# A change to a kernel

A Trainium2 kernel in raw Bass. Each change is traced through the code before it is run; then its result is given, and at the end why.

## The inputs

From the reference program:

~~~python
D_MODEL = 2048
BATCH = 1
SEQ = 256
DEPTH = 1
DEC_BATCH = 8
DEC_SEQ = 1
PAST_LEN = 1024
PAGE_SIZE = 128
H_R = 4
DK_R = 256
DV_R = 256
W_R = H_R * DV_R
CHUNK = 128
ROPE_BASE = 10000.0
GN_EPS = 1e-6
H_F = 8
D_F = 128
W_F = H_F * D_F
Q_BLOCK = 128
D_FF = -(-8 * D_MODEL // (3 * 256)) * 256
D_PLE = 256
LN_EPS = 1e-5
ALPHA = (2.0 * DEPTH) ** 0.25
BETA = (8.0 * DEPTH) ** -0.25
IN_SIZES = (H_R * DK_R, H_R * DK_R, H_R * DV_R, H_R * DV_R, W_F, W_F, W_F, H_F, D_MODEL, D_MODEL)
N_IN = sum(IN_SIZES)
kernel_name = 'hybrid_retention_fox_decoder_step'
~~~

The reference program's inputs, by name, type and shape:

~~~text
x_prompt: float32 [1, 256, 2048]
x_sample: float32 [8, 1, 2048]
state_ret: float32 [1, 8, 4, 256, 256]
cache_k: float32 [1, 80, 128, 8, 128]
cache_v: float32 [1, 80, 128, 8, 128]
cache_logf: float32 [1, 80, 128, 8]
page_table: int32 [8, 8]
p_prompt: float32 [1, 1, 256, 256]
p_sample: float32 [1, 8, 1, 256]
ln_emb_g: float32 [2048]
ln_emb_b: float32 [2048]
w_in: float32 [1, 2048, 11272]
b_f: float32 [1, 8]
gn_g: float32 [1, 4, 256]
w_ret_proj: float32 [1, 1024, 2048]
w_fox_proj: float32 [1, 1024, 2048]
w_out: float32 [1, 2048, 2048]
ln1_g: float32 [1, 2048]
ln1_b: float32 [1, 2048]
w1: float32 [1, 2048, 5632]
w3: float32 [1, 2048, 5632]
w2: float32 [1, 5632, 2048]
w_pg: float32 [1, 2048, 2048]
w_pe: float32 [1, 256, 2048]
ln2_g: float32 [1, 2048]
ln2_b: float32 [1, 2048]
~~~

## The kernel

This version passes the check below. Parts that the changes do not touch are left out, as marked.

~~~python
from contextlib import ExitStack
import numpy as np
import concourse.bass as bass
from concourse import mybir
F32 = mybir.dt.float32
F32R = mybir.dt.float32r
I32 = mybir.dt.int32
ALU = mybir.AluOpType
ACT = mybir.ActivationFunctionType
AX = mybir.AxisListType
ds = bass.ds
P = 128
RING = 4
AHEAD = 3
PAGES = 4
# ... lines 16 to 27 left out
VALUE_AT = (27, 31, 35, 39)
# ... lines 29 to 31 left out
def due(c, at):
    return STARTS.index(c - at) if c - at in STARTS else None
# ... lines 34 to 36 left out
def shape_constants(SEQ, DEC, PAST, H_R):
# ... lines 38 to 52 left out
    parts = {
        "ident": np.eye(P), "eps": np.tile([[1e-5, 1e-6]], (P, 1)), "le": le, "ones": ones, "gt": gt,
# ... lines 55 to 58 left out
    at, where = 0, {}
# ... lines 60 to 64 left out
    def __init__(self, src, rhs, kt0, n_kt, acc, first, last, ready=None):
        self.src, self.rhs, self.kt0, self.n_kt = src, rhs, kt0, n_kt
        self.acc, self.first, self.last, self.ready = acc, first, last, ready
class Phase:
# ... lines 69 to 72 left out
        self.per = [sum(c.first for c in chunks if c.acc == a) for a in (0, 1)]
# ... lines 74 to 76 left out
    def number(self, it, j):
        return it * len(self.chunks) + (self.chunk0 + j)
    def group(self, it, j):
        acc = self.chunks[j].acc
        before = sum(c.first for c in self.chunks[:j + 1] if c.acc == acc) - 1
# ... lines 82 to 84 left out
class Chain:
    def __init__(self, eng, sem):
        self.eng, self.sem, self.base, self.n = eng, sem, 0, 0
    def step(self, ins):
        self.n += 1
        ins.then_inc(self.sem, 1)
        self.eng.wait_ge(self.sem, self.base + self.n)
    def enter(self, it, per):
        self.start, self.per = self.base + self.n, per
# ... lines 94 to 99 left out
def layer_kernel(nc, a, where, gammas, dims):
    D, SEQ, DEC, NPG, NPOOL, H_R, H_F, D_FF = (dims[k] for k in ("D", "SEQ", "DEC", "NPG", "NPOOL", "H_R", "H_F", "D_FF"))
    T = SEQ + DEC
    DT = D // P
# ... lines 104 to 109 left out
    with ctx:
# ... lines 111 to 114 left out
        made = {}
        def place(name, shape, dt, at=None):
            size = int(np.prod(shape[1:])) * 4
            if at is None:
                at, top[0] = top[0], (top[0] + size + 31) // 32 * 32
            assert at % 32 == 0 and at + size <= slab_bytes, (name, at, size)
            made[name] = (at, size)
            return nc.alloc_sbuf_tensor_at(name, shape, dt, offset=base + at)
        def after(name):
            return (made[name][0] + made[name][1] + 31) // 32 * 32
# ... lines 125 to 129 left out
        orT_hi = place("orT_hi", [P, 8, T], F32R)
# ... lines 131 to 138 left out
        page = place("page", [P, PAGES, 1024], F32)
# ... lines 140 to 147 left out
        stateT = place("stateT", [P, H_R, 2, 256], F32, at=(made["cst"][0] + where["mask"][0] * 4 + 31) // 32 * 32)
# ... lines 149 to 151 left out
        pT_hi = place("pT_hi", [P, 2, T], F32R)
# ... lines 153 to 177 left out
        ptab = place("ptab", [1, DEC * NPG], I32)
        ptabP = place("ptabP", [DEC * NPG, 1], I32)
        stat = place("stat", [P, 64], F32)
        small = place("small", [P, 4, 64], F32)
        softs = place("softs", [P, 24], F32)
        def const(name, rows=P):
            at, n = where[name]
            return cst[0:rows, at:at + n]
        ident = const("ident")
# ... lines 187 to 219 left out
        assert after("vr8") <= made["page"][0]
        mix_hi = place("mix_hi", [P, DT, T], F32R, at=made["stateS"][0])
        mix_lo = place("mix_lo", [P, DT, T], F32R, at=after("mix_hi"))
        usum = place("usum", [P, 2, T], F32, at=after("mix_lo"))
        assert after("usum") <= made["cst"][0]
        uT = place("uT", [P, DT, T], F32, at=region)
        side = place("side", [P, DT, T], F32, at=after("uT"))
        assert after("side") <= made["stateS"][0]
        x1_hi = place("x1_hi", [P, DT, T], F32R, at=made["orT_hi"][0])
        x1_lo = place("x1_lo", [P, DT, T], F32R, at=after("x1_hi"))
        assert after("x1_lo") <= region
        scr = made["hT_hi"][0]
        lnsq = place("lnsq", [P, 2, 4, T], F32, at=scr)
        rstd = place("rstd", [P, T], F32, at=after("lnsq"))
        sgt = place("sgt", [P, 2, T], F32, at=after("rstd"))
        gact = place("gact", [P, 2, T], F32, at=after("sgt"))
        stF = place("stF", [P, 2, 2, 2, 256], F32, at=after("gact"))
        vbc = place("vbc", [P, H_R, 256], F32, at=after("stF"))
# ... lines 238 to 249 stand in the diff
        acc = [ctx.enter_context(nc.psum_tensor(f"acc{i}", [P, 2, 512], F32)) for i in range(2)]
        X = ctx.enter_context(nc.psum_tensor("X", [P, 4, 512], F32))
        q_rows = nc.dram_tensor("q_rows", [DEC, 1024], F32, kind="Internal").ap()
        v_rows = nc.dram_tensor("v_rows", [DEC, 1024], F32, kind="Internal").ap()
        def sem(name):
            return ctx.enter_context(nc.semaphore(name))
        raw_in = [sem(f"raw_in{i}") for i in range(RING)]
        st_in = [sem(f"st_in{i}") for i in range(2)]
        st_stored = [sem(f"st_stored{i}") for i in range(2)]
        x_in = [sem(f"x_in{i}") for i in range(5)]
        page_in = [sem(f"page_in{i}") for i in range(PAGES)]
        names = """hi_made lo_made multiplied act_step dve_step ident_in cst_in parrows_in wff_in bf_in ptab_in p_in
          cst_par xn_made xn_act_made xn_scale xs_var x_std xT_ps lf_made wff_hi wff_made side_ps h_made h_hi h_lo ln_std lsg_abs lsg_ln logf_made
          p_hi p_made past_in past_made decay_ps f_evac f_q_sb q_stored f_ktok_ps f_ktok_sb f_score_ps f_score_sb f_exp
          f_prob f_probT_ps f_probT_sb f_vtok_ps f_vtok_sb f_o_ps f_o_hi f_o_lo f_store_k f_store_v f_decay lfd_made
          snew_ps snew_made bias_made r_evac r_rope r_kd_ps r_ps1 r_kd_sb r_st_sb r_v_ps r_v_sb r_o_ps r_o_sb r_s_ps
          r_s_sb r_sum_ps r_cen r_sq r_std r_y r_hi r_lo r_store_s r_store_v q_in page_used sc_made
          soft_ps dg_made sm_made ex_made es_made probT_made pv_ps ov_made vb_in st_scaled
# ... lines 268 to 274 stand in the diff
        def piece(w, col, kt0, n_kt):
            def src(it):
                return w[kt0 * P:(kt0 + n_kt) * P, ds(col(it), NC)].rearrange("(t p) n -> p t n", p=P)
# ... lines 278 to 286 left out
        RQ, RK, RV, RG, FQ, FK, FV, FF = (1024 * i for i in range(8))
        GR = FF + H_F
        GF = GR + D
# ... lines 290 to 293 left out
        def heads(order, per, ready=None):
# ... lines 295 to 300 left out
        phKV = Phase(plan, 2, heads([FK, FV], 512))
# ... lines 302 to 329 left out
        def _(sp):
            sp.dma_start(xtok[0:DEC, 2, :], a["x_sample"]).then_inc(x_in[4], 16)
            for t in range(2):
                for half in range(2):
                    cols = slice(half * 1024, half * 1024 + 1024)
                    sp.dma_start(xtok[:, t, cols], a["x_prompt"][t * P:(t + 1) * P, cols]).then_inc(x_in[t * 2 + half], 16)
            sp.wait_ge(x_in[2], 16)
            def load(ph, it, j):
                c, n = ph.chunks[j], ph.number(it, j)
                src = c.src(it)
                sp.wait_ge(S["lo_made"], n + 1)
                sp.sem_inc(S["sp_step"], 1)
                sp.dma_start(raw[:, j % RING, 0:c.n_kt, :], src).then_inc(raw_in[j % RING], 16)
# ... lines 343 to 346 left out
            for j in range(len(phQ.chunks)):
                load(phQ, 0, j)
                if j == RING - 1:
                    sp.dma_start(wff[:, :, :], a["w_in"][:, FF:FF + H_F].rearrange("(t p) n -> p t n", p=P)).then_inc(S["wff_in"], 16)
                    sp.dma_start(ptok[:, 0:2, :], a["p_prompt"].rearrange("(t p) d -> p t d", p=P)).then_inc(S["p_in"], 16)
                    sp.dma_start(ptok[0:DEC, 2, :], a["p_sample"]).then_inc(S["p_in"], 16)
                    sp.dma_start(bf[:, :], a["b_f"].rearrange("(o n) -> o n", o=1).partition_broadcast(P)).then_inc(S["bf_in"], 16)
                    sp.dma_start(cst[:, n_first:n_const], a["shape_constants"][:, n_first:n_const]).then_inc(S["cst_in"], 16)
            for ph in (phKV, phR, phG):
# ... lines 356 to 367 left out
            for j in range(len(phLast.chunks)):
                load(phLast, 0, j)
            for i in range(8):
# ... lines 371 to 378 stand in the diff
            return it * n_body + (c0 + j // RING + 1)
        def split_hi(act, ph, it, j):
            n, s, k = ph.number(it, j), j % RING, ph.n_kt(j)
            act.wait_ge(raw_in[s], slot_uses(ph, it, j) * 16)
            act.wait_ge(S["multiplied"], n + 1)
            nc.scalar.activation(whi[:, s, 0:k, :], raw[:, s, 0:k, :], ACT.Copy).then_inc(S["hi_made"], 1)
        def split_lo(dve, ph, it, j):
            n, s, k = ph.number(it, j), j % RING, ph.n_kt(j)
            dve.wait_ge(S["hi_made"], n + 1)
            nc.vector.tensor_tensor(wlo[:, s, 0:k, :], raw[:, s, 0:k, :], whi[:, s, 0:k, :].bitcast(F32),
                                    ALU.subtract).then_inc(S["lo_made"], 1)
        def group_done(eng, ph, it, j):
            eng.wait_ge(S["multiplied"], ph.number(it, j) + (RING + 1))
        def side_ahead(split, eng, j):
            if j < len(phPE.chunks):
                split(eng, phPE, 0, j)
            else:
                split(eng, phP, 0, j - len(phPE.chunks))
# ... lines 397 to 399 left out
        def _(pe):
            mm, tr = nc.tensor.matmul, nc.tensor.transpose
            pe.wait_ge(S["ident_in"], 16)
            pe.wait_ge(S["parrows_in"], 16 * 7)
            tr(X[:, 0, 0:104], prow[0:104, :], ident[0:104, 0:104]).then_inc(S["cst_par"], 1)
            def h_tiles(k0, k1):
                for k in range(k0, k1):
# ... lines 407 to 416 left out
                    tr(X[:, b, SEQ:T], xtok[0:DEC, 2, k * P:(k + 1) * P], ident[0:DEC, 0:DEC]).then_inc(S["xT_ps"], 1)
# ... lines 418 to 437 left out
            def multiply(ph, it, j):
                c, n, s = ph.chunks[j], ph.number(it, j), j % RING
                xh, xl = c.rhs
                if c.first:
                    pe.wait_ge(free[c.acc], ph.group(it, j) + 1)
# ... lines 443 to 777 left out
            def token_rows(q, t, k0, n_k):
                n, b = (P, P, DEC)[t], (q * 3 + t) % 4
                if q * 3 + t >= 4:
                    pe.wait_ge(S["tok_made"], q * 3 + t - 3)
                for k in range(k0, k0 + n_k):
                    last = tr(X[0:n, b, k * P:(k + 1) * P], uT[:, q * 4 + k, t * P:t * P + n], ident)
                last.then_inc(S["tok_ps"], 1)
# ... lines 785 to 794 left out
            pe.wait_ge(S["u_made"], 9)
            pe.wait_ge(S["tok_made"], 12)
            for t in range(3):
# ... lines 798 to 827 stand in the diff
            link = Chain(act, S["act_step"])
            act.dma_start(cst[:, 0:n_first], a["shape_constants"][:, 0:n_first]).then_inc(S["ident_in"], 16)
            for n, name in enumerate(("ln_emb_g", "ln_emb_b", "ln1_g", "ln1_b", "ln2_g", "ln2_b")):
# ... lines 831 to 833 left out
            eps_ln, eps_gn = const("eps")[:, 0:1], const("eps")[:, 1:2]
            act.wait_ge(x_in[4], 16)
            xs, rest = xtok[0:DEC, 2, :], h32[0:DEC, 0:8, :].rearrange("p k t -> p (k t)")[:, 0:D]
            link.step(A(rest, xs, ACT.Copy, accum_out=stat[0:DEC, 50:51]))
            link.step(A(stat[0:DEC, 51:52], stat[0:DEC, 50:51], ACT.Copy, scale=-1.0 / D))
            link.step(A(rest, xs, ACT.Square, bias=stat[0:DEC, 51:52], accum_out=stat[0:DEC, 52:53]))
            A(stat[0:DEC, 42:43], stat[0:DEC, 52:53], ACT.Sqrt, bias=eps_ln[0:DEC, :], scale=1.0 / D).then_inc(S["xs_var"], 1)
            act.wait_ge(S["ln_std"], 1)
            A(stat[:, 40:41], stat[:, 33:34], ACT.Sqrt, bias=eps_ln).then_inc(S["x_std"], 1)
            act.wait_ge(S["xn_scale"], 1)
            for q in range(4):
                if q == 2:
                    act.wait_ge(S["ln_std"], 2)
                    A(stat[:, 41:42], stat[:, 35:36], ACT.Sqrt, bias=eps_ln).then_inc(S["x_std"], 1)
                A(xtok[:, 0, q * 512:(q + 1) * 512], xtok[:, 0, q * 512:(q + 1) * 512], ACT.Identity, bias=stat[:, 48:49], scale=stat[:, 44:45])\
                    .then_inc(S["xn_act_made"], 1)
            for k in range(DT):
# ... lines 851 to 853 left out
                A(hT_hi[:, k, :], h32[:, k, :], ACT.Copy).then_inc(S["h_hi"], 1)
            act.wait_ge(S["wff_in"], 16)
            A(wff_hi[:, :, :], wff[:, :, :], ACT.Copy).then_inc(S["wff_hi"], 1)
            def side_hi():
                act.wait_ge(S["side_ps"], 2)
                A(pT_hi[:, :, :], X[:, 2:4, 0:T], ACT.Copy).then_inc(S["p_hi"], 1)
            def forget_logs():
                act.wait_ge(S["lsg_abs"], 1)
                link.step(A(stat[:, 0:16], stat[:, 0:16], ACT.Exp, scale=-1.0))
                link.step(A(small[0:8, 3, 0:8], small[0:8, 3, 0:8], ACT.Exp, scale=-1.0))
                A(stat[:, 0:16], stat[:, 0:16], ACT.Ln, bias=1.0)
                A(small[0:8, 3, 0:8], small[0:8, 3, 0:8], ACT.Ln, bias=1.0).then_inc(S["lsg_ln"], 1)
            def fox_values(it):
# ... lines 867 to 869 left out
                A(vtok[:, :, :], X[:, 0:2, :], ACT.Copy).then_inc(S["f_vtok_sb"], 1)
                A(vs8[:, :], X[0:DEC, 2, :], ACT.Copy).then_inc(S["f_vtok_sb"], 1)
            def fox_result(it):
# ... lines 873 to 879 stand in the diff
                    A(scx[:, :, :], scx[:, :, :], ACT.Exp).then_inc(S["ex_made"], 1)
            for j in range(len(phQ.chunks)):
                split_hi(act, phQ, 0, j + AHEAD)
# ... lines 883 to 886 left out
                if phQ.chunks[j].last:
                    group_done(act, phQ, 0, j)
                    i0, ac = j // 4 * 2, phQ.chunks[j].acc
                    A(qT8[:, i0:i0 + 2, :], acc2(ac), ACT.Copy, scale=QS).then_inc(free[ac], 1)
                    act.wait_ge(free[ac], phQ.group(0, j) + 2)
                    A(qS[:, i0:i0 + 2, :], qT8[:, i0:i0 + 2, SEQ:T], ACT.Copy).then_inc(S["f_evac"], 1)
            for it in range(phKV.iters):
                for j in range(len(phKV.chunks)):
                    split_hi(act, phKV, it, j + AHEAD)
                    if phKV.chunks[j].last:
                        dst, src_s, i0 = ((kT4, kS, 0), (kT4, kS, 2), (vT4, vS, 0), (vT4, vS, 2))[j // 4]
                        group_done(act, phKV, it, j)
                        ac = phKV.chunks[j].acc
                        A(dst[:, i0:i0 + 2, :], acc2(ac), ACT.Copy).then_inc(free[ac], 1)
                        act.wait_ge(free[ac], phKV.group(it, j) + 2)
                        A(src_s[:, it * 4 + i0:it * 4 + i0 + 2, :], dst[:, i0:i0 + 2, SEQ:T], ACT.Copy).then_inc(S["f_evac"], 1)
                    if it == 0 and j == 0:
                        act.wait_ge(S["f_ktok_ps"], 1)
                        A(q8[:, :, :], X[0:DEC, 2:4, :], ACT.Copy).then_inc(S["f_q_sb"], 1)
# ... lines 906 to 909 left out
                    if j == 9:
# ... lines 911 to 913 left out
                        A(ktok[:, :, :], X[:, 0:2, :], ACT.Copy).then_inc(S["f_ktok_sb"], 1)
                        A(ks8[:, :], X[0:DEC, 2, :], ACT.Copy).then_inc(S["f_ktok_sb"], 1)
# ... lines 916 to 922 left out
                    if j == 14:
                        act.wait_ge(S["f_probT_ps"], it + 1)
                        A(probT4[:, :, :], X[:, :, 0:3 * P], ACT.Copy).then_inc(S["f_probT_sb"], 1)
                    sample_step(phKV.number(it, j))
            def ret_result(it, i):
                act.wait_ge(S["r_y"], it * 2 + i + 1)
                k = (it * 2 + i) * 2
                A(orT_hi[:, k:k + 2, 0:SEQ], oR[:, i, :, :], ACT.Copy).then_inc(S["r_hi"], 1)
            for it in range(phR.iters):
                for j in range(len(phR.chunks)):
# ... lines 933 to 942 left out
                    if phR.chunks[j].last and j >= 16:
# ... lines 944 to 946 left out
                        if g < 2:
                            A(rv2[:, g, :, :], acc2(ac), ACT.Copy).then_inc(free[ac], 1)
                            act.wait_ge(free[ac], phR.group(it, j) + 2)
                            A(rvS[:, it * 2 + g, :, :], rv2[:, g, :, SEQ:T], ACT.Copy)
                        else:
# ... lines 952 to 955 left out
                            A(sgS[:, it * 2 + g - 2, :, :], sg2[:, g - 2, :, SEQ:T], ACT.Copy).then_inc(S["r_evac"], 1)
# ... lines 957 to 970 left out
                    if j == 24:
# ... lines 972 to 976 left out
                        A(vtok2[:, :, :, :].rearrange("p h t c -> p h (t c)"), X[:, 1:3, :], ACT.Copy).then_inc(S["r_v_sb"], 1)
                        A(vr8[:, :], X[0:DEC, 0, :], ACT.Copy).then_inc(S["r_v_sb"], 1)
                    if j == 25:
# ... lines 980 to 982 left out
                        A(oR[:, :, :, :].rearrange("p h e t -> p h (e t)"), X[:, 1:3, :], ACT.Copy).then_inc(S["r_o_sb"], 1)
# ... lines 984 to 999 left out
            for it in range(phG.iters):
                for j in range(len(phG.chunks)):
# ... lines 1002 to 1012 left out
                    if c == LAST_STATE + 5:
                        act.wait_ge(S["own_ps"], 4)
                        A(small[:, 2, 0:32], X[:, 1, 0:32], ACT.Sqrt, bias=eps_gn, scale=1.0 / 256.0).then_inc(S["t_std"], 1)
                    if c == LAST_STATE + 7:
                        act.wait_ge(S["t_or"], 1)
                        A(orT_hi[:, :, SEQ:T], orS[:, :, :, :].rearrange("p h e b -> p (h e) b"), ACT.Copy).then_inc(S["t_hi"], 1)
            for j in range(len(phYR.chunks)):
                split_hi(act, phYR, 0, j + AHEAD)
                sample_step(phYR.number(0, j))
                if j == 11:
                    act.wait_ge(S["t_of"], 1)
                    A(ofT_hi[:, :, SEQ:T], small[:, 0, :].rearrange("p (h b) -> p h b", h=H_F), ACT.Copy).then_inc(S["t_hi"], 1)
            act.wait_ge(S["st_ps"], DEC + 1)
            with act.Fori(0, phYF.iters) as it:
                for j in range(len(phYF.chunks)):
                    split_hi(act, phYF, it, j + AHEAD)
                    if phYF.chunks[j].last:
                        act.wait_ge(S["mix_made"], it * 2 + (j // 2 + 1))
                        k = it * 4 + j // 2 * 2
                        A(mix_hi[:, ds(k, 2), :], gate[:, ds(k, 2), 0, :], ACT.Copy).then_inc(S["mix_hi_made"], 1)
# ... lines 1033 to 1035 left out
            def square(q):
# ... lines 1037 to 1039 left out
                A(lnsq[:, q % 2, :, :], uT[:, q * 4:q * 4 + 4, :], ACT.Square).then_inc(S["sq_made"], 1)
            def deviation():
                act.wait_ge(S["lnv_ps"], 4)
                A(rstd[:, :], X[:, 1, 0:T], ACT.Sqrt, bias=eps_ln, scale=1.0 / D).then_inc(S["lnstd_made"], 1)
# ... lines 1044 to 1048 left out
            def side_out(j):
                group_done(act, phPE, 0, j)
                ac = phPE.chunks[j].acc
                A(side[:, j * 2:j * 2 + 2, :], acc2(ac), ACT.Copy).then_inc(free[ac], 1)
# ... lines 1053 to 1063 left out
            for q in range(4):
# ... lines 1065 to 1070 left out
                for k in range(q * 4, q * 4 + 4):
# ... lines 1072 to 1075 left out
                    A(x1_hi[:, k, :], uT[:, k, :], ACT.Copy).then_inc(S["x1_hi_made"], 1)
# ... lines 1077 to 1084 left out
            def state_scale(it, half):
                act.wait_ge(st_in[half], it * 16 + (16 * DEC // 2 + 16))
                for i in range(2):
                    st = stF[:, half, i, :, :].rearrange("p d e -> p (d e)")
                    last = A(st, st, ACT.Copy, scale=gammas[half * 2 + i])
                last.then_inc(S["st_scaled"], 1)
            for half, (ups, down) in enumerate(ffn):
                for pair0, up in ups:
                    g0 = pair0 - half * HF2 // 2
                    with act.Fori(0, up.iters) as it:
                        for j in range(len(up.chunks)):
# ... lines 1096 to 1102 left out
                            if j == 7:
                                act.wait_ge(S["g_made"], it + (pair0 + 1))
                                A(g_hi[:, ds(it * 2 + g0 * 2, 2), :], gact[:, :, :], ACT.Copy).then_inc(S["g_hi_made"], 1)
                with act.Fori(0, down.iters) as it:
                    for j in range(len(down.chunks)):
# ... lines 1108 to 1119 stand in the diff
            link = Chain(dve, S["dve_step"])
            for name, n in CREDIT.items():
                dve.sem_inc(S[name], n)
            def stats(t, half):
# ... lines 1124 to 1127 left out
            def norm_scale(t, n):
                link.step(V.reciprocal(stat[0:n, 44 + t:45 + t], stat[0:n, 40 + t:41 + t]))
            def normalise(q):
                cols = slice(q * 512, (q + 1) * 512)
                V.tensor_scalar(xtok[:, 1, cols], xtok[:, 1, cols], stat[:, 34:35], stat[:, 45:46], ALU.subtract, ALU.mult).then_inc(S["xn_made"], 1)
                V.tensor_scalar(xtok[0:DEC, 2, cols], xtok[0:DEC, 2, cols], stat[0:DEC, 51:52], stat[0:DEC, 46:47], ALU.add, ALU.mult)\
                    .then_inc(S["xn_made"], 1)
            def h_rows(k0, k1):
                for k in range(k0, k1):
                    dve.wait_ge(S["xT_ps"], k + 1)
                    V.tensor_scalar(h32[:, k, :], X[:, k % 4, 0:T], par[:, k:k + 1], par[:, 16 + k:17 + k], ALU.mult, ALU.add)\
# ... lines 1139 to 1141 left out
            V.bn_aggr(stat[:, 32:34], small[:, 0, 0:24]).then_inc(S["ln_std"], 1)
# ... lines 1143 to 1148 left out
            V.bn_aggr(stat[:, 34:36], small[:, 1, 0:24]).then_inc(S["ln_std"], 1)
# ... lines 1150 to 1169 left out
            V.tensor_tensor(wff_lo[:, :, :], wff[:, :, :], wff_hi[:, :, :].bitcast(F32), ALU.subtract).then_inc(S["wff_made"], 1)
            def side_lo():
# ... lines 1172 to 1174 left out
                V.tensor_tensor(pT_lo[:, :, :], X[:, 2:4, 0:T], pT_hi[:, :, :].bitcast(F32), ALU.subtract).then_inc(S["p_made"], 1)
# ... lines 1176 to 1188 left out
            def forget_made():
# ... lines 1190 to 1192 left out
                V.tensor_tensor(logf_tok[:, :, :].rearrange("p t h -> p (t h)"), zt, stat[:, 0:16], ALU.subtract).then_inc(S["logf_made"], 1)
                V.tensor_tensor(logfS[:, :], zs, small[0:8, 3, 0:8], ALU.subtract).then_inc(S["logf_made"], 1)
                dve.wait_ge(S["logf_made"], 2)
                dve.wait_ge(S["h_lo"], DT)
            def fox_result(it):
                dve.wait_ge(S["f_o_hi"], it + 1)
                V.tensor_tensor(ofT_lo[:, it * 4:it * 4 + 4, 0:SEQ], X[:, 0:2, :].rearrange("p b (i t) -> p (b i) t", i=2),
                                ofT_hi[:, it * 4:it * 4 + 4, 0:SEQ].bitcast(F32), ALU.subtract).then_inc(S["f_o_lo"], 1)
            def sample_step(c):
                for p, at in enumerate(KEY_AT):
                    m = due(c, at)
                    if m is not None:
# ... lines 1205 to 1208 left out
                        dve.wait_ge(page_in[n % 2], (n // 2 + 1) * 16)
# ... lines 1210 to 1215 left out
                if m is not None:
                    if m == 0:
                        dve.wait_ge(S["bias_made"], 1)
                    dve.wait_ge(S["page_used"], HEADS + (m + 1) * NPG * H_F)
# ... lines 1220 to 1223 left out
                    V.tensor_reduce(mx1[:, :], scx[:, 0:NPG, :].rearrange("s p h -> s h p"), axis=AX.X, op=ALU.max).then_inc(S["sc_made"], 1)
# ... lines 1225 to 1380 left out
            def own_norm():
# ... lines 1382 to 1384 left out
                for e in range(2):
                    ins = V.tensor_tensor(orS[:, :, e, :], orS[:, :, e, :], rec, ALU.mult)
# ... lines 1387 to 1462 left out
            with dve.Fori(0, phO.iters) as it:
                link.enter(it, 8)
                for j in range(len(phO.chunks)):
                    split_lo(dve, phO, it, j + AHEAD)
                    if phO.chunks[j].last:
# ... lines 1468 to 1475 left out
                        ins = V.tensor_tensor(usum[:, :, :], usum[:, :, :], u, ALU.add)
# ... lines 1477 to 1482 left out
            def norm(g0):
# ... lines 1484 to 1487 left out
                for q in range(4):
                    u = uT[:, q * 4:q * 4 + 4, :]
                    V.tensor_tensor(u, u, sgt[:, 0:1, :].broadcast_to([P, 4, T]), ALU.subtract).then_inc(S["cen_made"], 1)
# ... lines 1491 to 1496 left out
                for q in range(4):
                    u = uT[:, q * 4:q * 4 + 4, :]
                    V.tensor_tensor(u, u, rstd[:, :].unsqueeze(1).broadcast_to([P, 4, T]), ALU.mult).then_inc(S["scaled"], 1)
# ... lines 1500 to 1505 left out
                    for k in range(q * 4, q * 4 + 2):
                        dve.wait_ge(S["x1_hi_made"], k + 1)
                        V.tensor_tensor(x1_lo[:, k, :], uT[:, k, :], x1_hi[:, k, :].bitcast(F32), ALU.subtract).then_inc(S["x1_lo_made"], 1)
            norm(32)
            with dve.Fori(0, phP.iters) as it:
                link.enter(it, 8)
                for j in range(len(phP.chunks)):
                    split_lo(dve, phP, it, j + AHEAD)
                    if phP.chunks[j].last:
# ... lines 1515 to 1518 left out
                        V.scalar_tensor_tensor(out=u, in0=u, scalar=ALPHA, in1=sgt[:, :, :], op0=ALU.mult, op1=ALU.add).then_inc(S["r_res"], 1)
                link.leave(phP.iters)
            def down_step(ph, it, j, last_half):
# ... lines 1522 to 1524 left out
                V.tensor_tensor(u, u, acc2(n), ALU.add).then_inc(free[n], 1)
# ... lines 1526 to 1539 left out
            for half, (ups, down) in enumerate(ffn):
                for pair0, up in ups:
                    g0 = pair0 - half * HF2 // 2
                    with dve.Fori(0, up.iters) as it:
                        link.enter(it, 1)
                        for j in range(len(up.chunks)):
# ... lines 1546 to 1548 left out
                            if j == 7:
# ... lines 1550 to 1556 left out
                                V.tensor_tensor(g_lo[:, ds(it * 2 + g0 * 2, 2), :], gact[:, :, :], g_hi[:, ds(it * 2 + g0 * 2, 2), :].bitcast(F32), ALU.subtract)\
# ... lines 1558 to 1564 left out
            def block_stats(q, t, k0):
                n, b = (P, P, DEC)[t], (q * 3 + t) % 4
                i = q * 2 + k0 // 2
                return V.bn_stats(small[0:n, t, i * 6:i * 6 + 6], X[0:n, b, k0 * P:(k0 + 2) * P])
# ... lines 1569 to 1575 stand in the diff
                block_stats(q, t, 0)
                if q < 3:
                    block_stats(q, t, 2)
                gained(q, t, 0, 4 if q < 3 else 2)
            for j in range(len(phLast.chunks)):
# ... lines 1581 to 1591 stand in the diff
                if j in (2, 4, 6):
                    token_step(j // 2 - 1, 2)
                if j == 9:
                    for t in range(3):
                        token_step(3, t)
                if phLast.chunks[j].last:
                    n = phLast.chunks[j].acc
                    group_done(dve, phLast, 0, j)
                    u = uT[:, 12 + n * 2:14 + n * 2, :]
                    V.tensor_tensor(u, u, acc2(n), ALU.add).then_inc(free[n], 1)
                    dve.wait_ge(free[n], phLast.group(0, j) + 2)
                    dve.sem_inc(S["u_made"], 1)
            for t in range(3):
                dve.wait_ge(S["tok_ps"], 13 + t)
                ins = block_stats(3, t, 2)
            link.step(ins)
            for t, n in enumerate((P, P, DEC)):
                ins = V.bn_aggr(moments[0:n, t, :], small[0:n, t, 0:48])
            ins.then_inc(S["ln_std"], 1)
            for t in range(3):
                gained(3, t, 2, 2)
# ... lines 1613 to 1630 stand in the diff
            pool.dma_start(ptab[:, :], a["page_table"]).then_inc(S["ptab_in"], 16)
            pool.wait_ge(S["ptab_in"], 32)
            pool.indirect_dma_start(out=Lp[:, :], out_offset=None, in_=a["cache_logf"].rearrange("n s h -> n (s h)"),
                                    in_offset=bass.IndirectOffsetOnAxis(ap=ptabP[:, :], axis=0)).then_inc(S["past_in"], 16)
            for k in range(DT):
                pool.wait_ge(S["h_hi"], k + 1)
                nc.gpsimd.tensor_tensor(hT_lo[:, k, :], h32[:, k, :], hT_hi[:, k, :].bitcast(F32), ALU.subtract).then_inc(S["h_lo"], 1)
            pool.wait_ge(S["ptab_in"], 32)
# ... lines 1639 to 1641 left out
            def store_keys(it):
                cols = slice(it * 512, it * 512 + 512)
                pool.wait_ge(S["f_ktok_sb"], it * 2 + 2)
                pool.dma_start(a["fox_k_prompt"].rearrange("(t p) c -> p t c", p=P)[:, :, cols], ktok[:, :, :]).then_inc(S["f_store_k"], 16)
                pool.dma_start(a["fox_k_sample"][:, cols], ks8[:, :]).then_inc(S["f_store_k"], 16)
            def store_values(it):
                cols = slice(it * 512, it * 512 + 512)
                pool.wait_ge(S["f_vtok_sb"], it * 2 + 2)
                pool.dma_start(a["fox_v_prompt"].rearrange("(t p) c -> p t c", p=P)[:, :, cols], vtok[:, :, :]).then_inc(S["f_store_v"], 16)
                pool.dma_start(a["fox_v_sample"][:, cols], vs8[:, :]).then_inc(S["f_store_v"], 16)
            def load_key(n):
                if n >= 2:
# ... lines 1654 to 1664 stand in the diff
                pool.dma_start(qbc[:, :], q_rows[m:m + 1, :].partition_broadcast(P)).then_inc(S["q_in"], 16)
            def load_state(k):
                if k >= 2:
# ... lines 1668 to 1670 left out
            def load_half(k, half):
                if k:
                    pool.wait_ge(st_stored[half], k * 16)
                pool.dma_start(stF[:, half, :, :, :].rearrange("p h d e -> p (h d) e"),
                               a["state_ret"][k:k + 1, half * 2:half * 2 + 2].rearrange("o h (d p) e -> p (o h d) e", p=P)).then_inc(st_in[half], 16)
            def load_state_value(k):
                if k:
                    pool.wait_ge(S["st_new"], 2 * k)
                pool.dma_start(vbc[:, :, :].rearrange("p h e -> p (h e)"), v_rows[k:k + 1, :].partition_broadcast(P)).then_inc(S["vb_in"], 16)
            def store_half(k, half):
                pool.wait_ge(S["st_new"], 2 * k + half + 1)
                pool.dma_start(a["ret_state_sample"][k:k + 1, half * 2:half * 2 + 2].rearrange("o h (d p) e -> p (o h d) e", p=P),
                               stF[:, half, :, :, :].rearrange("p h d e -> p (h d) e")).then_inc(st_stored[half], 16)
# ... lines 1684 to 1696 left out
            for c in range(FIRST, phYF.chunk0):
                for p, at in enumerate(KEY_AT):
                    m = due(c, at)
                    if m is not None and m * NPG + p + 2 < DEC * NPG:
# ... lines 1701 to 1711 stand in the diff
                    if c == phKV.number(it + 1, 2):
                        store_values(it)
                    if c == phR.number(it, 25):
# ... lines 1715 to 1724 stand in the diff
                    pool.wait_ge(S["r_lo"], 4)
                    load_state(0)
                    pool.wait_ge(S["multiplied"], phG.chunk0 + RING + 1)
                    load_state(1)
                k = state_due(c, 1)
                if k is not None and k + 2 < DEC:
                    load_state(k + 2)
            for q in range(4):
                for k in range(q * 4 + 2, q * 4 + 4):
                    pool.wait_ge(S["x1_hi_made"], k + 1)
                    nc.gpsimd.tensor_tensor(x1_lo[:, k, :], uT[:, k, :], x1_hi[:, k, :].bitcast(F32), ALU.subtract).then_inc(S["x1_lo_pool"], 1)
# ... lines 1736 to 1739 left out
            for k in range(DEC):
# ... lines 1741 to 1743 left out
                store_half(k, 1)
                if k + 1 < DEC:
                    load_state_value(k + 1)
# ... lines 1747 to 1754 stand in the diff
            pool.wait_ge(S["r_store_v"], 32)
            pool.wait_ge(S["lf_stored"], 32)
            pool.wait_ge(st_stored[0], 16 * DEC)
            pool.wait_ge(st_stored[1], 16 * DEC)
SLAB_BASE = 16512
def kernel(**inputs):
# ... lines 1761 to 1763 left out
    _, SEQ, D = x["x_prompt"].shape
    DEC, NPG = x["page_table"].shape
    NPOOL, PAGE = x["cache_k"].shape[1:3]
    H_F, D_F = x["cache_k"].shape[3:]
    _, _, H_R, DK, DV = x["state_ret"].shape
    dims = {"D": D, "SEQ": SEQ, "DEC": DEC, "NPG": NPG, "NPOOL": NPOOL, "H_R": H_R, "H_F": H_F, "D_FF": x["w1"].shape[2]}
    blob, where, gammas = shape_constants(SEQ, DEC, NPG * PAGE, H_R)
    shaped = {
        "x_prompt": (SEQ, D), "x_sample": (DEC, D), "state_ret": (DEC, H_R, DK, DV),
# ... lines 1773 to 1799 left out
~~~

## The check

Each version is built for the chip and then run in the instruction-level simulator with its race detector on. The run must end, and the outputs must be finite and agree with the reference within bounds. A version can fail by a data race, a semaphore race, a deadlock, NaN or inf, wrong values, a read of memory that it has not written, or a refusal by the build. The simulator fills memory that was never written with NaN and refuses most reads of bytes that still belong to an earlier tile.

## Change 1, to the kernel above

~~~diff
--- before.py
+++ after.py
@@ -238,12 +238,17 @@
         assert after("vbc") <= made["orT_hi"][0]
         ug = place("ug", [P, 2, D], F32, at=made["x1_hi"][0])
         gB = place("gB", [P, D], F32, at=after("ug"))
-        lift = place("lift", [34, D], F32, at=after("gB"))
-        assert after("lift") <= after("x1_lo")
-        yS = place("yS", [DEC, D], F32, at=made["lnsq"][0])
-        shift = place("shift", [34, T], F32, at=made["rstd"][0])
+        tokS = place("tokS", [DEC, D], F32, at=after("gB"))
+        assert after("tokS") <= after("x1_lo")
+        rows = place("rows", [5, D], F32R, at=made["lnsq"][0])
+        bg = place("bg", [2, D], F32, at=made["stF"][0])
+        bg_hi = place("bg_hi", [2, D], F32R, at=made["vbc"][0])
+        assert after("rows") <= made["rstd"][0] and after("bg_hi") <= made["orT_hi"][0]
+        bg_lo = place("bg_lo", [2, D], F32R, at=made["stateT"][0])
+        shift = place("shift", [5, T], F32R, at=made["rstd"][0])
         moments, tail_rstd, tail_std = stat[:, 0:6].rearrange("p (t v) -> p t v", t=3), stat[:, 8:11], stat[:, 12:15]
-        offset = stat[:, 16:22].rearrange("p (t v) -> p t v", t=3)
+        tail_off = stat[:, 24:27]
+        offset = pT_hi[:, 0, 0:15].rearrange("p (t v) -> p t v", t=3)
         g_hi = place("g_hi", [P, HF2, T], F32R, at=after("uT"))
         g_lo = place("g_lo", [P, HF2, T], F32R, at=after("g_hi"))
         assert after("g_lo") <= made["usum"][0]
@@ -268,7 +273,7 @@
           st_new st_ps qd_made oe_made own_ps orS_made lf_stored t_of t_cen t_sq
           t_std t_or t_hi t_lo mix_made mix_hi_made mix_lo_made u_made lnm_ps cen_made sq_made
           lnv_ps lnstd_made x1_made x1_hi_made x1_lo_made x1_lo_pool r_res g_made g_hi_made g_lo_made scaled x1_act_made
-          tok_ps tok_made rows_in off_made shift_ps y_tok y8_tok y_stored acc0_free acc1_free sp_step""".split()
+          tok_ps tok_made rows_in bg_hi_made bg_lo_made off_made y_tok y8_tok y_stored acc0_free acc1_free sp_step""".split()
         S = {n: sem(n) for n in names}
         free = [S["acc0_free"], S["acc1_free"]]
         W = {k: a[k] for k in ("w_in", "w_ret_proj", "w_fox_proj", "w_out", "w1", "w3", "w2", "w_pg", "w_pe")}
@@ -371,8 +376,8 @@
                 t, cols = i % 2, slice(i // 2 * 512, i // 2 * 512 + 512)
                 sp.wait_ge(S["y_tok"], i + 1)
                 sp.dma_start(a["y_prompt"][t * P:(t + 1) * P, cols], ug[:, t, cols]).then_inc(S["y_stored"], 16)
-            sp.wait_ge(S["y8_tok"], 4)
-            sp.dma_start(a["y_sample"], yS[:, :]).then_inc(S["y_stored"], 16)
+            sp.wait_ge(S["y8_tok"], 1)
+            sp.dma_start(a["y_sample"], tokS[:, :]).then_inc(S["y_stored"], 16)
             sp.wait_ge(S["y_stored"], 16 * 9)
         def slot_uses(ph, it, j):
             n_body, c0 = len(ph.chunks) // RING, ph.chunk0 // RING
@@ -798,30 +803,23 @@
                 token_rows(3, t, 2, 2)
             pe.wait_ge(S["off_made"], 1)
             for t, n in enumerate((P, P, DEC)):
-                last = mm(X[32:34, 0, t * P:t * P + n], offset[0:n, t, :], ident[0:n, 0:n], start=True, stop=True)
+                last = mm(X[0:5, 0, t * P:t * P + n], offset[0:n, t, :].bitcast(F32), ident[0:n, 0:n], start=True, stop=True)
             last.then_inc(S["tok_ps"], 1)
+            pe.wait_ge(S["rows_in"], 128)
             pe.wait_ge(S["off_made"], 2)
             pe.wait_ge(S["tok_made"], 15)
-            def shift_prompt(i, out):
-                t, q = i % 2, i // 2
-                mm(out, shift[32:34, t * P:(t + 1) * P], lift[32:34, q * 512:(q + 1) * 512], start=True, stop=True).then_inc(S["shift_ps"], 1)
-            def scale_sample(q, out):
-                mm(out, shift[0:34, SEQ:T], lift[0:34, q * 512:(q + 1) * 512], start=True, stop=True).then_inc(S["shift_ps"], 1)
-            shift_prompt(0, acc[0][:, 0, :])
-            shift_prompt(1, acc[0][:, 1, :])
-            shift_prompt(2, acc[1][:, 0, :])
-            scale_sample(0, X[0:DEC, 0, :])
-            shift_prompt(3, acc[1][:, 1, :])
-            scale_sample(1, X[0:DEC, 1, :])
-            shift_prompt(4, X[:, 2, :])
-            shift_prompt(5, X[:, 3, :])
-            pe.wait_ge(S["y_tok"], 1)
-            shift_prompt(6, acc[0][:, 0, :])
-            pe.wait_ge(S["y_tok"], 2)
-            shift_prompt(7, acc[0][:, 1, :])
-            for q in (2, 3):
-                pe.wait_ge(S["y8_tok"], q - 1)
-                scale_sample(q, X[0:DEC, q - 2, :])
+            def shifted(t, q, out):
+                n = (P, P, DEC)[t]
+                mm(out, shift[:, t * P:t * P + n], rows[:, q * 512:(q + 1) * 512], start=True, stop=True).then_inc(S["tok_ps"], 1)
+            shifted(0, 0, acc[0][:, 0, :])
+            shifted(1, 0, acc[0][:, 1, :])
+            shifted(0, 1, acc[1][:, 0, :])
+            shifted(1, 1, acc[1][:, 1, :])
+            for q in range(4):
+                shifted(2, q, X[0:DEC, q, :])
+            for i in range(4, 8):
+                pe.wait_ge(S["y_tok"], i - 3)
+                shifted(i % 2, i // 2, acc[i // 2 % 2][:, i % 2, :])
         @block.scalar
         def _(act):
             A = nc.scalar.activation
@@ -873,7 +871,22 @@
                 act.wait_ge(S["f_o_ps"], it + 1)
                 A(ofT_hi[:, it * 4:it * 4 + 4, 0:SEQ], X[:, 0:2, :].rearrange("p b (i t) -> p (b i) t", i=2), ACT.Copy)\
                     .then_inc(S["f_o_hi"], 1)
+            def load_value(n):
+                if n >= 2:
+                    act.wait_ge(S["pv_ps"], n)
+                number = act.value_load(ptab[0:1, n:n + 1], min_val=0, max_val=NPOOL - 1)
+                act.dma_start(page[:, 2 + n % 2, :], a["cache_v"][ds(number, 1)].rearrange("o s c -> s (o c)")).then_inc(page_in[2 + n % 2], 16)
             def sample_step(c):
+                for i, at in enumerate(VALUE_AT):
+                    m = due(c, at + 1)
+                    if m is not None and m * NPG + 2 * i + 2 < DEC * NPG:
+                        load_value(m * NPG + 2 * i + 2)
+                        load_value(m * NPG + 2 * i + 3)
+                if c == phKV.number(1, 5):
+                    act.wait_ge(S["ptab_in"], 32)
+                    act.wait_ge(S["decay_ps"], 1)
+                    load_value(0)
+                    load_value(1)
                 m = due(c, EXP_AT)
                 if m is not None:
                     act.wait_ge(S["sm_made"], m + 1)
@@ -1108,12 +1121,11 @@
                         split_hi(act, down, it, j + AHEAD)
             for j in range(AHEAD, len(phLast.chunks)):
                 split_hi(act, phLast, 0, j)
-            A(stat[:, 24:25], eps_ln, ACT.Sqrt)
+            act.wait_ge(S["rows_in"], 48)
+            A(bg_hi[:, :], bg[:, :], ACT.Copy).then_inc(S["bg_hi_made"], 1)
+            A(stat[:, 28:29], eps_ln, ACT.Sqrt)
             act.wait_ge(S["ln_std"], 3)
             A(tail_std, moments[:, :, 1], ACT.Sqrt, bias=eps_ln).then_inc(S["x_std"], 1)
-            for q, n in enumerate((4, 6, 11, 12)):
-                act.wait_ge(S["shift_ps"], n)
-                A(yS[:, q * 512:(q + 1) * 512], X[0:DEC, q % 2, :], ACT.Copy).then_inc(S["y8_tok"], 1)
         @block.vector
         def _(dve):
             V = nc.vector
@@ -1569,7 +1581,7 @@
             def gained(q, t, k0, n_k):
                 n, b = (P, P, DEC)[t], (q * 3 + t) % 4
                 cols = slice((q * 4 + k0) * P, (q * 4 + k0 + n_k) * P)
-                out = ug[:, t, cols] if t < 2 else lift[0:DEC, cols]
+                out = ug[:, t, cols] if t < 2 else tokS[:, cols]
                 V.tensor_tensor(out, X[0:n, b, k0 * P:(k0 + n_k) * P], gB[0:n, cols], ALU.mult).then_inc(S["tok_made"], 1)
             def token_step(q, t):
                 dve.wait_ge(S["tok_ps"], q * 3 + t + 1)
@@ -1581,11 +1593,13 @@
                 if j + AHEAD < len(phLast.chunks):
                     split_lo(dve, phLast, 0, j + AHEAD)
                 if j == 0:
-                    V.memset(lift[0:32, :], 0.0)
-                    V.memset(shift[0:32, :], 0.0)
-                    V.memset(moments, 0.0)
-                    link.step(V.memset(offset, 1.0))
+                    link.step(V.memset(moments, 0.0))
+                    link.step(V.memset(tail_off, 1.0))
+                    link.step(V.tensor_copy(offset[:, :, 0:2], tail_off.unsqueeze(2).broadcast_to([P, 3, 2])))
                     dve.wait_ge(S["rows_in"], 48)
+                if j == 8:
+                    dve.wait_ge(S["bg_hi_made"], 1)
+                    V.tensor_tensor(bg_lo[:, :], bg[:, :], bg_hi[:, :].bitcast(F32), ALU.subtract).then_inc(S["bg_lo_made"], 1)
                 if j in (1, 3, 5):
                     token_step(j // 2, 0)
                     token_step(j // 2, 1)
@@ -1613,18 +1627,23 @@
             dve.wait_ge(S["x_std"], 3)
             dve.wait_ge(S["ln_std"], 3)
             link.step(V.reciprocal(tail_rstd, tail_std))
-            V.tensor_scalar(shift[0:DEC, SEQ:T], ident[0:DEC, 0:DEC], tail_rstd[0:DEC, 2:3], None, ALU.mult)
-            V.scalar_tensor_tensor(out=offset[:, :, 1], in0=moments[:, :, 0], scalar=-1.0, in1=tail_rstd, op0=ALU.mult, op1=ALU.mult)\
-                .then_inc(S["off_made"], 1)
+            link.step(V.scalar_tensor_tensor(out=tail_off, in0=moments[:, :, 0], scalar=-1.0, in1=tail_rstd, op0=ALU.mult, op1=ALU.mult))
+            link.step(V.tensor_copy(offset[:, :, 2:4], tail_off.unsqueeze(2).broadcast_to([P, 3, 2])))
+            V.tensor_tensor(offset[:, :, 4], tail_off, offset[:, :, 2].bitcast(F32), ALU.subtract).then_inc(S["off_made"], 1)
             dve.wait_ge(S["tok_ps"], 16)
-            V.tensor_copy(shift[32:34, :], X[32:34, 0, 0:T]).then_inc(S["off_made"], 1)
+            V.tensor_copy(shift[:, :], X[0:5, 0, 0:T]).then_inc(S["off_made"], 1)
             dve.wait_ge(S["tok_made"], 15)
-            for i, n in enumerate((1, 2, 3, 5, 7, 8, 9, 10)):
+            def finished(i):
                 t, cols = i % 2, slice(i // 2 * 512, i // 2 * 512 + 512)
-                out = (acc[0][:, 0, :], acc[0][:, 1, :], acc[1][:, 0, :], acc[1][:, 1, :], X[:, 2, :], X[:, 3, :], acc[0][:, 0, :], acc[0][:, 1, :])[i]
-                dve.wait_ge(S["shift_ps"], n)
-                V.scalar_tensor_tensor(out=ug[:, t, cols], in0=ug[:, t, cols], scalar=tail_rstd[:, t:t + 1], in1=out, op0=ALU.mult, op1=ALU.add)\
-                    .then_inc(S["y_tok"], 1)
+                dve.wait_ge(S["tok_ps"], 17 + i + (4 if i >= 4 else 0))
+                V.scalar_tensor_tensor(out=ug[:, t, cols], in0=ug[:, t, cols], scalar=tail_rstd[:, t:t + 1], in1=acc[i // 2 % 2][:, i % 2, :],
+                                       op0=ALU.mult, op1=ALU.add).then_inc(S["y_tok"], 1)
+            for i in range(6):
+                finished(i)
+            V.scalar_tensor_tensor(out=tokS[:, :], in0=tokS[:, :], scalar=tail_rstd[0:DEC, 2:3], in1=X[0:DEC, :, :].rearrange("p b c -> p (b c)"),
+                                   op0=ALU.mult, op1=ALU.add).then_inc(S["y8_tok"], 1)
+            for i in range(6, 8):
+                finished(i)
         @block.gpsimd
         def _(pool):
             pool.dma_start(ptabP[:, :], a["page_table"].rearrange("o n -> n o")).then_inc(S["ptab_in"], 16)
@@ -1654,11 +1673,6 @@
                     pool.wait_ge(S["page_used"], HEADS + (n - 1) * H_F)
                 number = pool.value_load(ptab[0:1, n:n + 1], min_val=0, max_val=NPOOL - 1)
                 pool.dma_start(page[:, n % 2, :], a["cache_k"][ds(number, 1)].rearrange("o s c -> s (o c)")).then_inc(page_in[n % 2], 16)
-            def load_value(n):
-                if n >= 2:
-                    pool.wait_ge(S["pv_ps"], n)
-                number = pool.value_load(ptab[0:1, n:n + 1], min_val=0, max_val=NPOOL - 1)
-                pool.dma_start(page[:, 2 + n % 2, :], a["cache_v"][ds(number, 1)].rearrange("o s c -> s (o c)")).then_inc(page_in[2 + n % 2], 16)
             def load_query(m):
                 if m:
                     pool.wait_ge(S["page_used"], HEADS + m * NPG * H_F)
@@ -1701,11 +1715,6 @@
                         load_key(m * NPG + p + 2)
                     if p == NPG - 1 and m is not None and m + 1 < DEC:
                         load_query(m + 1)
-                for i, at in enumerate(VALUE_AT):
-                    m = due(c, at)
-                    if m is not None and m * NPG + 2 * i + 2 < DEC * NPG:
-                        load_value(m * NPG + 2 * i + 2)
-                        load_value(m * NPG + 2 * i + 3)
                 for it in range(2):
                     if c == phKV.number(it, 10):
                         store_keys(it)
@@ -1715,10 +1724,6 @@
                         store_ret_values(it)
                     if c == phR.number(it, 27):
                         store_ret_state(it)
-                if c == phKV.number(1, 5):
-                    pool.wait_ge(S["decay_ps"], 1)
-                    load_value(0)
-                    load_value(1)
                 if c == phG.chunk0:
                     pool.wait_ge(S["r_store_v"], 32)
                     pool.wait_ge(S["r_store_s"], 32)
@@ -1747,8 +1752,14 @@
                     load_half(k + 1, 1)
             pool.wait_ge(S["multiplied"], ffn[1][1].chunk0 + RING)
             pool.dma_start(gB[:, :], a["ln2_g"].rearrange("(o n) -> o n", o=1).partition_broadcast(P)).then_inc(S["rows_in"], 16)
-            pool.dma_start(lift[32:33, :], a["ln2_b"].rearrange("(o n) -> o n", o=1)).then_inc(S["rows_in"], 16)
-            pool.dma_start(lift[33:34, :], a["ln2_g"].rearrange("(o n) -> o n", o=1)).then_inc(S["rows_in"], 16)
+            pool.wait_ge(st_stored[0], 16 * DEC)
+            pool.wait_ge(st_stored[1], 16 * DEC)
+            for n, name in enumerate(("ln2_b", "ln2_g")):
+                pool.dma_start(bg[n:n + 1, :], a[name].rearrange("(o n) -> o n", o=1)).then_inc(S["rows_in"], 16)
+            pool.wait_ge(S["bg_hi_made"], 1)
+            pool.wait_ge(S["bg_lo_made"], 1)
+            for n, (part, r) in enumerate(((bg_hi, 0), (bg_lo, 0), (bg_hi, 1), (bg_lo, 1), (bg_hi, 1))):
+                pool.dma_start(rows[n:n + 1, :], part[r:r + 1, :]).then_inc(S["rows_in"], 16)
             pool.wait_ge(S["f_store_k"], 64)
             pool.wait_ge(S["f_store_v"], 64)
             pool.wait_ge(S["r_store_s"], 32)
~~~

### Trace

1. The diff, in order.
- Placement: `lift`, `yS` and the old `shift` go. New are `tokS` [8,2048], `rows` [5,2048] F32R at lnsq, `bg` at stF, `bg_hi` at vbc, `bg_lo` at stateT, `shift` [5,T] F32R at rstd, `tail_off` at stat 24:27, and `offset` inside pT_hi.
- Semaphores: `shift_ps` goes; `bg_hi_made` and `bg_lo_made` come.
- SP: waits `y8_tok` 1 and stores `tokS`.
- PE: transposes five offset columns, then runs 12 K=5 matmuls into acc and X, counted on `tok_ps`.
- ACT: takes over `load_value`; makes `bg_hi`; its dummy Sqrt moves to stat 28; its yS copies go.
- DVE: `tokS` output, new memsets, `bg_lo`, the offset split, `finished(i)`, one sample instruction.
- Pool: value loads go; it loads `bg`, then five copies into `rows`.

2. Bytes. T is 264. `lnsq` takes 2\*4\*264\*4 = 8448 bytes and `rows` 8192, so it ends before `rstd`. `shift` is 1056 bytes, the size of `rstd`. `bg` is 8192, exactly stF. `bg_hi` is 8192 on a 4096-byte vbc, so it runs 4096 beyond. From `scr` it ends at 8448+1056+2112+2112+8192+8192 = 30112; hT_hi alone is 16896. The start of orT_hi is left out, but the printed assert guards it; two h tensors before it would give 33792. `ug`+`gB`+`tokS` = 32768 within the 33792 of x1_hi and x1_lo. `bg_lo` is 8192, the size of stateT.

3. Who held those bytes? Pool waits `st_stored[0]` and `st_stored[1]` at `16 * DEC` before writing `bg`, so every stF store has landed. Each store waited `st_new`, so the state updates, including the reads of vbc, precede it. ACT writes `bg_hi` after `rows_in` 48, which follows those waits. The extra 4096 bytes have no later printed tile than the h tensors. `tokS` is first written after `rows_in` 48, which follows the wait on `multiplied` past the up phases, the last readers of x1.

4. Is pT_hi dead and unshared when DVE writes `offset` at j == 0? It feeds the side phase phPE, which precedes the ffn; DVE has since passed the group waits of later phases. uT, side, mix and usum are used while pT_hi must still hold its data, so it cannot share those ranges. Nor can it lie under lnsq through sgt, which the `norm(32)` step uses during phPE. Closed.

5. `rows_in`. gB 16, two bg rows 32, total 48. The five row copies wait `bg_hi_made` and `bg_lo_made`, both of which follow a wait at 48. So 48 has only one set of increments, and 48+80 = 128 matches PE. No partial completion can satisfy either wait.

6. Can the new handshake hang? DVE at j == 0 waits for 48; Pool's conditions are all ffn work, with state scaling inside the finished Fori loops. At j == 8 DVE waits `bg_hi_made`, which ACT gives only after its last phLast `split_hi`. `slot_uses` divides the chunk count by RING and j == 9 exists, so 12 is the smallest length. With 12, DVE at j == 8 runs `split_lo` of chunk 11 first; that waited `hi_made` for chunk 11, so ACT has finished its splits. With 16, ACT's last split needs chunk 11 multiplied, whose low part is already issued. The token rows PE then meets need counts up to 8, while DVE has reached 9 by j == 6. No cycle.

7. The row copies have F32R source and destination. The Trainium skill's DMA page says a float32r source is read as float32, so such a destination casts, and a cast is allowed only from GpSimd. These are `pool.dma_start`, so legal; the values are already rounded. Two new `bg` loads are F32 to F32.

8. Arithmetic. Offset columns: 1, 1, hi, hi, lo. `rows`: b_hi, b_lo, g_hi, g_lo, g_hi. The product is b + hi\*(g_hi+g_lo) + lo\*g_hi, the shift b − mean\*rstd\*g up to the tiny lo\*g_lo. `ug` and `tokS` hold x\*g and are scaled by `tail_rstd`. All five columns are filled on 128 partitions: memset and copy of 0:2, copy of 2:4, subtraction into 4. Each read of a fresh result follows a `link.step`. The transpose matmul takes both operands as F32, [n,5] against [n,n], giving [5,n]; the later one takes F32R on both sides, contraction 5, output 128 or 8 by 512, one bank each. Three `start=True` writes to bank 0 use disjoint columns and never accumulate, so clearing bits does no harm.

9. `tok_ps` by hand. The transposes end at 16. Prompt 0..3 give 17..20, samples 21..24, prompt 4..7 give 25..28. `finished(0)` waits 17, `finished(3)` 20, `finished(4)` 17+4+4 = 25, `finished(7)` 28. The sample instruction follows `finished(5)`, which waited for 26, above 24. Banks: PE for i=4 waits `y_tok` 1, the read of acc[0] bank 0; i=7 waits 4, the read of acc[1] bank 1. X bank 0 is rewritten after `off_made` 2, the other banks after `tok_made` 15. The skill's PSUM page forbids two engines in one bank and quadrant; while DVE reads X, PE writes only acc. `y_stored` still totals 9\*16.

10. `load_value` on ACT. DRAM to SBUF without cast is legal on its hardware queue, and SP already issues such register-offset loads. The table read needs `ptab_in` 32, waited at `phKV.number(1, 5)` before the first. The first loads wait `decay_ps`; what page slots 2 and 3 covered is left out, but Pool's own h32 reads reach ACT because DVE waits `h_lo` 16 in `forget_made`, ahead of the DVE work that `decay_ps` follows.

11. Could ACT stall there for ever? A load at offset 28 waits `pv_ps` n and n+1. Without a credit, n=3 would need page 2, which is consumed at offset 31. `load_key` uses HEADS + (n−1)\*H_F for the same double buffer, so n here reads as (n−1)+1 with a credit of one; the CREDIT table is left out. With that credit, offset 28 needs only PE's step 27, and `split_hi` of chunk 31 has been issued already. Even without it, chunk 31's high part is issued before the wait. Middle: m=3, i=1 loads pages 28 and 29. Last: m=7, i=2 loads 62 and 63; i=3 gives 64 and is skipped. ACT calls `sample_step` in KV and YR as printed; in R and G the calls fall in left-out lines, where the exponent step must already be reached.

12. Is `decay_ps` produced before PE needs more than ACT has split at (1,5)? ACT has split chunk 8 by then. PE's decay position is left out; no printed line puts it later than that. This stays the one unproven wait.

13. stat 28:29 does not touch `tail_off` 24:27, and moments, 8:11 and 12:15 are disjoint from it.

14. Weighing. No fault follows from printed lines. The riskiest new access is the ACT-issued write of page slots 2 and 3; reuse is closed by `act.wait_ge(S["pv_ps"], n)`, first use by `act.wait_ge(S["decay_ps"], 1)`. The tail closes by counts. The forecast is a pass, with a hang at the ACT waits as the main remaining risk.

Verdict before the run: it passes the check (chance of passing: 77 in 100).

### Result

The version passed the check. It also gave the right result on a Trainium2 chip.

## Why change 1 passed

A near version failed with a data race:

~~~text
RaceCondition: Single-core race (core 0)
WRITE(bg_152) without proper synchronization with prior op READ(stF_146) that updates st_stored0 to 128, but this WRITE only waited on st_stored0 >= 112. Both are SDMA packets (numbered per (queue, engine) ring, over the whole run, in the order their producers registered them): prior is packets on SWDGE queue 0 (qPoolDynamic) engines 0,1,2,3,4,5,6,7,8,9,10,11,12,13,14,15 (#136 on engine 0); current is packets on SWDGE queue 0 (qPoolDynamic) engines 0,1,2,3,4,5,6,7,8,9,10,11,12,13,14,15 (#139 on engine 0): the two DMAs spray these bytes over their engines differently (or the simulator does not  [cut]
[cut]
~~~

From that version to this one:

~~~diff
--- before.py
+++ after.py
@@ -1753,4 +1753,6 @@
             pool.wait_ge(S["multiplied"], ffn[1][1].chunk0 + RING)
             pool.dma_start(gB[:, :], a["ln2_g"].rearrange("(o n) -> o n", o=1).partition_broadcast(P)).then_inc(S["rows_in"], 16)
+            pool.wait_ge(st_stored[0], 16 * DEC)
+            pool.wait_ge(st_stored[1], 16 * DEC)
             for n, name in enumerate(("ln2_b", "ln2_g")):
                 pool.dma_start(bg[n:n + 1, :], a[name].rearrange("(o n) -> o n", o=1)).then_inc(S["rows_in"], 16)
~~~

The easiest place to break is the new `bg`, placed at `made["stF"][0]`. `store_half` still reads those bytes by DMA to send out the last states. Pool's `pool.wait_ge(st_stored[0], 16 * DEC)` and its twin for `st_stored[1]` now stand before the `bg` loads. With DEC = 8 each waits for 128, the full count of eight stores.

In the near version those two lines are missing there. Its message names WRITE(bg_152) against READ(stF_146), a read that updates `st_stored0` to 128 while the write had waited only for 112. That 112 is the last wait in `load_half`, `k * 16` with k = 7. It proves seven stores, not the eighth. Both DMAs sit on Pool's queue, and the message says that they spray the bytes over the engines differently, or gives a second possibility that is cut off. The Trainium skill's DMA page agrees that nothing orders DMAs across engines and that the full completion count is the ordering available. The rule comes from the message and that page.

ACT writes `bg_hi`, which starts at vbc, only after `rows_in` reaches 48, and that count follows Pool's wait on `st_new` in `store_half`, which covers the reads of vbc. The passing version gave right values on the chip; the near version on a chip is not run.

The trace in hindsight. The forecast was right. Step 3 decided it: it asks who held stF and closes with both waits at `16 * DEC`, exactly the lines that the near version lacks. Step 14 ranked the page slots as riskiest, while the near run points to stF.

Step 2 only sized `bg_lo` against stateT, and no step showed that stateT's readers were finished. Step 10 (what page slots 2 and 3 covered), step 11 (the `pv_ps` credit and ACT's calls in R and G) and step 12 (where PE gives `decay_ps`) rested on left-out lines. The pass settles for this build that these waits end and that no race was reported. The recounts of `rows_in` (48, then 128) and `tok_ps` (16 to 28) hold.

To carry over. When a new buffer is placed over one that earlier DMAs still read, check that its first write waits for the full completion count of the last of those DMAs, even on the same issuing queue where the two DMAs may spray the bytes over their engines differently; here the wait that guarded the previous reuse was one DMA short.
